# A change to a kernel

A Trainium2 kernel in raw Bass. Each change is traced through the code before it is run; then its result is given, and at the end why.

## The inputs

From the reference program:

~~~python
D_MODEL = 1024
BATCH = 1
SEQ = 256
DEPTH = 2
GRID_W = 64
MEM_LEN = 256
HEAD_DIM = 64
DA_HEADS = 4
DA_VDIM = 2 * HEAD_DIM
DA_QK = DA_HEADS * 2 * HEAD_DIM
DA_V = DA_HEADS * DA_VDIM
Q_BLOCK = 128
NA_HEADS = 8
NA_W = NA_HEADS * HEAD_DIM
NA_WIN_ROWS = 8
NA_WIN_COLS = 16
NA_QCOLS = 16
NA_KCOLS = 32
SC_W = 512
SC_K = 3
N_BRANCH = 3
BRANCH_W = 512
IN_SPLITS = (DA_QK, DA_QK, DA_V, NA_W, NA_W, NA_W, SC_W, SC_W, SC_W, N_BRANCH * D_MODEL)
IN_COLS = 7680
XA_HEADS = 4
XA_DIM = D_MODEL // XA_HEADS
D_FF = 2816
FFN_K = 3
ROPE_THETA = 10000.0
LN_EPS = 1e-5
D_MIX = D_MODEL
GLA_HEADS = 4
GLA_DK = 64
GLA_DV = 128
GLA_QK = GLA_HEADS * GLA_DK
GLA_WIDTH = GLA_HEADS * GLA_DV
GLA_LOWRANK = 16
GLA_TAU = 16.0
GLA_CHUNK = 64
SSD_HEADS = 8
SSD_HEADDIM = 64
SSD_WIDTH = SSD_HEADS * SSD_HEADDIM
SSD_GROUPS = 2
SSD_STATE = 64
SSD_BC = SSD_GROUPS * SSD_STATE
SSD_CONV = 4
SSD_CONV_DIM = SSD_WIDTH + 2 * SSD_BC
SSD_CHUNK = 128
D_FF_2 = 3584
N_EXPERTS = 8
TOP_K = 2
EPS = 1e-6
def setup_inputs(seed=0):
    out = dict(first_inputs(seed))
    for name, value in second_inputs(seed + 1).items():
        if name != "x":
            out[name + "_2"] = value
    return out
def setup_inputs(seed=0):
    import zlib
    import numpy as np
    out = dict(_drawn_inputs(seed))
    spreads = {}
    factors = {'lam_q1': 3.766,
     'lam_q2': 4.191,
     'lam_k2': 5.825,
     'subln_g': 8.0,
     'rpb': 8.0,
     'ffn_conv_b': 7.385,
     'norm1_w_2': 3.745,
     'gla_a_b_2': 5.076,
     'gla_norm_w_2': 8.0,
     'conv_b_2': 6.269,
     'ssd_norm_w_2': 26.762,
     'norm2_w_2': 3.473,
     'final_norm_w_2': 23.072,
     'd_skip_2': 30.057}
    for name, (base, spread) in spreads.items():
        noise = np.random.default_rng([zlib.crc32(name.encode()), seed]).standard_normal(out[name].shape)
        drawn = base * np.exp(spread * noise) if base else spread * noise
        out[name] = __import__('jax').numpy.asarray(drawn.astype(out[name].dtype))
    for name, factor in factors.items():
        out[name] = (out[name] * factor).astype(out[name].dtype)
    return out
~~~

## The kernel

This version passes the check below. Parts that the changes do not touch are left out, as marked.

~~~python
import math
from contextlib import ExitStack, contextmanager
import numpy as np
import concourse.bass as bass
from concourse import mybir
F32 = mybir.dt.float32
F32R = mybir.dt.float32r
ALU = mybir.AluOpType
ACT = mybir.ActivationFunctionType
AX = mybir.AxisListType
P = 128
TOK = 256
D = 1024
KD = D // P
# ... lines 15 to 17 left out
CH = 2048
CW = CH // KD
# ... lines 20 to 22 left out
ETILES = EC // P
# ... lines 24 to 33 left out
    def __init__(self, eng, own, given=()):
        self.eng, self.own, self.last = eng, own, own
        self.here, self.followed = {s.name: 1 for s in given}, set()
    def now(self, sem):
        return self.here.get(sem.name, 0)
    def bump(self, sem, by=1):
        self.followed.add(sem.name)
        self.here[sem.name] = self.here.get(sem.name, 0) + by
    def next(self, sem, by=1):
        self.bump(sem, by)
        return self.now(sem)
    def count(self, sem):
        self.last = sem if sem is not None else self.own
        self.bump(self.last)
        return self.last
# ... lines 49 to 58 left out
C_ID, C_ROT, C_COS, C_SIN, C_TRI, C_BAN, C_DIAG, C_WIN, C_HALF, C_EPS1, C_EPS2, C_ONE, C_IOTA = (
    0, 128, 256, 512, 768, 896, 1024, 1152, 1216, 1218, 1219, 1220, 1221)
C_ALL = C_IOTA + P
A_LNG, A_LNB, A_SUB, A_SCW, A_FF, A_LAM0, A_LAM1, A_LAMV = 0, 24, 48, 49, 61, 149, 150, 151
A_ALL = A_LAMV + 256
B_N1, B_N2, B_ADA, B_AB, B_GN, B_CW, B_CB, B_DTB, B_ALOG, B_DS, B_SN = 0, 8, 16, 64, 66, 67, 91, 97, 105, 113, 117
# ... lines 65 to 95 left out
def program(nc, io):
    w_in, w_branch, w_mix, xa_q, xa_kv, xa_o, ffn_in, ffn_out = (
        io[n] for n in ("w_in", "w_branch", "w_mix_out", "xa_q", "xa_kv", "xa_o", "ffn_w_in", "ffn_w_out"))
    with ExitStack() as ctx:
        def sb(name, *shape, dt=F32):
            return ctx.enter_context(nc.sbuf_tensor(name, [P, *shape], dt))
        def sem(name):
            return ctx.enter_context(nc.semaphore(name))
        def tiles(ap, k):
            return ap.rearrange("p (k t) -> p k t", k=k)
        def spread(ap, k):
            return ap.rearrange("p (o t) -> p o t", o=1).broadcast_to([P, k, ap.shape[1]])
        ring_head = sb("ring_head", 6, CH)
        xT = sb("xT", KD, TOK)
        work = sb("work", 2 * CH)
        yT = tiles(work[:, 0:CH], KD)
        merged = tiles(work[:, CH:2 * CH], KD)
        bias = work[:, 0:3072].rearrange("p (h j c) -> p h j c", h=8, j=6)
        memT = sb("memT", KD, TOK)
        kb = sb("kb", 4, TOK)
# ... lines 116 to 120 left out
        probs = sb("probs", 2, 512)
        const = sb("const", C_ALL)
        ones = sb("ones", P)
# ... lines 124 to 126 left out
        std = sb("std", TOK)
# ... lines 128 to 137 left out
        dta, route, second = (sb(n, 2, 8) for n in ("dta", "route", "second"))
        cumt = sb("cumt", 24)
# ... lines 140 to 148 left out
        with ExitStack() as loads:
            ring_tail = in_scope(loads, "ring_tail", SLOTS - 6, CH)
            with ExitStack() as mixer:
                qa, ka, qb, gb, gc, hc = (in_scope(mixer, n, 4, TOK) for n in ("qa", "ka", "qb", "gb", "gc", "hc"))
                va, vb = (in_scope(mixer, n, 2, 512) for n in ("va", "vb"))
                qhalf = [[in_scope(mixer, f"qhalf{a}{m}", 4, TOK) for m in range(2)] for a in range(2)]
# ... lines 155 to 164 left out
        ident = const[:, C_ID:C_ID + P]
        rot = const[:, C_ROT:C_ROT + P]
        tri = const[:, C_TRI:C_TRI + P]
        half = [const[:, C_HALF + m:C_HALF + m + 1] for m in range(2)]
        eps1, eps2, one = (const[:, c:c + 1] for c in (C_EPS1, C_EPS2, C_ONE))
        banks = ctx.enter_context(nc.psum_tensor("bank", [P, 8, 512], F32))
        bank = [banks[:, b, :] for b in range(8)]
        alr = scores[:, 1, 0:TOK]
        half_kv = probsT[:, :, :, :, :].rearrange("p a b c t -> p (a b c t)")
        qe = [tiles(half_kv[:, 512 * m:512 * m + 512], 2) for m in range(2)]
# ... lines 175 to 182 stand in the diff
        seg = flat[:, CH:2 * CH].rearrange("p (c h t) -> p c h t", c=2, h=8)
        xw = kb[:, 0:2, :].rearrange("p k t -> p (k t)")
        dtraw, dtabs, dt, aexp, wtail = (small[:, c:c + n] for c, n in ((0, 16), (16, 16), (32, 16), (48, 8), (56, 8)))
        logit, best, placef, pair = small[:, 0:16], small[:, 16:32], small[:, 32:48], small[:, 48:56]
        htok = work[:, CH:2 * CH].rearrange("p (t d) -> p t d", t=2)
        ye = memT[:, 4:8, :].rearrange("p k t -> p (k t)")
        select, weigh = (tiles(kb[:, i, :], 2) for i in range(2))
        esilu, eact = flat[:, 0:EC], flat[:, 1024:1024 + EC]
        both = tiles(banks[:, 6:8, :].rearrange("p b c -> p (b c)")[:, 0:EC], ETILES)
# ... lines 192 to 195 left out
        bank_full = [sem(f"bank_full{b}") for b in range(8)]
        bank_free = [sem(f"bank_free{b}") for b in range(8)]
        tensor_step, vector_step, scalar_step, pool_step = (sem(n + "_step") for n in ("tensor", "vector", "scalar", "pool"))
        inputs_in, mem_in, par_in, bias_in, par2_in = (sem(n) for n in ("inputs_in", "mem_in", "par_in", "bias_in", "par2_in"))
        windows_out = sem("windows_out")
        x_ready, y_ready, mean_ready, centred = sem("x_ready"), sem("y_ready"), sem("mean_ready"), sem("centred")
        x_pieces, y_pieces = sem("x_pieces"), sem("y_pieces")
# ... lines 203 to 207 left out
        heads_ready, merged_ready, lam_dot, lam_exp = sem("heads_ready"), sem("merged_ready"), sem("lam_dot"), sem("lam_exp")
# ... lines 209 to 219 left out
            "part_hi", "part_done", "gate_silu", "turn_ready", "turned", "eact_hi_ready", "eact_ready"))
        gather_full, gather_hi, gather_free = sem("gather_full"), sem("gather_hi"), sem("gather_free")
# ... lines 222 to 234 stand in the diff
            return (7 + 2 * c) % SLOTS
        def fills(u):
            return range(4 * (u // 3) + u % 3, 4 * (u // 3) + u % 3 + 1 + u % 3 // 2)
        def gate_rows(k):
            n, br = (k - 12) // 3, (0, 2, 1)[(k - 12) % 3]
# ... lines 240 to 246 stand in the diff
                with f.trip(per):
                    up(1, 2 * i + 1)
# ... lines 249 to 400 left out
        def _(pe):
            f = Follow(pe, tensor_step, free)
            turn, spent = [0], []
            def mm(out, lhsT, rhs, start, stop, done=None, **kw):
                ins = nc.tensor.matmul(out, lhsT, rhs, start=start, stop=stop, **kw)
                if done is not None:
                    ins.then_inc(f.count(done), 1)
                elif spent:
                    ins.then_inc(f.count(w_used[spent.pop()]), 1)
            def chunk(k=KD, n=CW, slot=None, pieces=1):
                s = turn[0] % SLOTS if slot is None else slot
                turn[0] += 1
                pe.wait_ge(w_loaded[s], f.next(w_loaded[s], 16 * pieces))
                return tiles(ring(s)[:, 0:k * n], k), s
            def open_bank(b):
                pe.wait_ge(bank_free[b], f.now(bank_free[b]))
                f.bump(bank_free[b])
            def piece(t, pieces, ready):
                if t == 6:
                    pe.wait_ge(ready, f.next(ready))
                elif t % 2 == 0:
                    pe.wait_ge(pieces, f.next(pieces))
            def by_features(b, x, w, k, done, normed=False):
# ... lines 424 to 430 stand in the diff
                w, s = chunk(k)
                open_bank(b)
                by_features(b, x, w, k, bank_full[b], normed)
                spent.append(s)
            def tokens(b, x):
                w, s = chunk()
                open_bank(b)
                for j in range(2):
                    for t in range(KD):
                        mm(bank[b][:, j * CW:(j + 1) * CW], x[:, t, j * P:(j + 1) * P], w[:, t, :],
                           t == 0, t == KD - 1, bank_full[b] if (j, t) == (1, KD - 1) else None)
                spent.append(s)
# ... lines 443 to 452 left out
            def taken(b):
                pe.wait_ge(bank_free[b], f.now(bank_free[b]))
# ... lines 455 to 533 left out
            for l in range(DEPTH):
                with f.trip(LAYER1):
# ... lines 536 to 650 left out
                    f.bump(x_ready)
                    ffn(FF1 // CW, FFN1_TRIP)
# ... lines 653 to 656 left out
            f.bump(x_ready)
            f.bump(x_pieces, 3)
# ... lines 659 to 684 stand in the diff
                    for j in range(4):
                        ins = nc.tensor.transpose(bank[2 + t][:, j * P:(j + 1) * P], qb[:, j, t * P:(t + 1) * P], ident)
                    ins.then_inc(f.count(bank_full[2 + t]), 1)
# ... lines 688 to 711 stand in the diff
                        h = 2 * j + m
                        for a in range(2):
                            at = m * TOK + a * P
                            mm(bank[j][:, at:at + P], va[:, a, h * P:(h + 1) * P], att[:, a, h, :], True, False,
                               skip_group_check=True)
                            for n in range(max(1, 2 * a), 2 * a + 2):
# ... lines 718 to 767 stand in the diff
                var_piece(3)
                spread_rstd()
                if l == 0:
                    ffn(FF2 // CW, FFN2_TRIP)
                else:
                    w, s = chunk(KD, 8)
                    open_bank(0)
# ... lines 775 to 781 left out
                    for q in range(4):
                        open_bank(4 + q)
                        for i in range(4):
                            ins = nc.tensor.transpose(bank[4 + q][:, i * P:(i + 1) * P],
# ... lines 786 to 885 left out
        def _(dve):
# ... lines 887 to 889 left out
            def pairs(b):
                return tiles(bank[b][:, :], 2)
            def take(b, dst, src=None):
                dve.wait_ge(bank_full[b], f.next(bank_full[b]))
                v.tensor_copy(dst, pairs(b) if src is None else src).then_inc(f.count(bank_free[b]), 1)
# ... lines 895 to 1095 left out
            def rms_gain(l, which, done=None):
                v.scalar_tensor_tensor(gain[:, :], mods[:, l, 24 * which + 8:24 * which + 16], 1.0,
                                       par2[l][:, 8 * which:8 * which + 8], ALU.add, ALU.mult).then_inc(f.count(done), 1)
            def add_gated(l, which, n, b, done):
                for i in range(2):
                    k = 2 * n + i
                    v.scalar_tensor_tensor(xT[:, k, :], pairs(b)[:, i, :], mods[:, l, 24 * which + 16 + k:24 * which + 17 + k],
                                           xT[:, k, :], ALU.mult, ALU.add).then_inc(f.count(done if i else vector_step), 1)
            dve.wait_ge(par2_in, f.next(par2_in, 80))
            for l in range(DEPTH):
                v.tensor_tensor(mods[:, l, :], mods[:, l, :], par2[l][:, B_ADA:B_ADA + 48], ALU.add).then_inc(f.count(vector_step), 1)
            for l in range(DEPTH):
                p2 = par2[l]
# ... lines 1109 to 1121 stand in the diff
                for tap in (3, 2, 1, 0):
                    s = 3 - tap
                    for j in range(6):
                        w = p2[:, B_CW + 6 * tap + j:B_CW + 6 * tap + j + 1]
                        if s == 0:
                            ins = v.tensor_scalar(dst[j], raw[j], w, p2[:, B_CB + j:B_CB + j + 1], ALU.mult, ALU.add)
                        else:
# ... lines 1129 to 1138 stand in the diff
                v.scalar_tensor_tensor(dt, dtraw, 0.0, dtabs, ALU.max, ALU.add).then_inc(f.count(vector_step), 1)
                dve.wait_ge(f.last, f.now(f.last))
                v.scalar_tensor_tensor(dta[:, :, :], tiles(dt, 2), -1.0, spread(aexp, 2), ALU.mult, ALU.mult).then_inc(f.count(dta_ready), 1)
                dve.wait_ge(decay_ln, f.next(decay_ln))
                v.scalar_tensor_tensor(z, z, 0.0, tiles(scores[:, 0, :], 2), ALU.min, ALU.subtract).then_inc(f.count(vector_step), 1)
# ... lines 1144 to 1146 left out
                run = probs[:, 0, :].rearrange("p (n c) -> p n c", c=64)
                zc = z.rearrange("p j (n c) -> p (j n) c", c=64)
                for n in range(8):
                    ins = v.tensor_tensor_scan(run[:, n, :], one.to_broadcast([P, 64]), zc[:, n, :], 0.0, ALU.mult, ALU.add)
                ins.then_inc(f.count(vector_step), 1)
# ... lines 1152 to 1157 stand in the diff
                v.scalar_tensor_tensor(qs, qa[:, 0:2, :], 0.125, grow2, ALU.mult, ALU.mult).then_inc(f.count(vector_step), 1)
                v.tensor_tensor(ke, qa[:, 2:4, :], shrink, ALU.mult).then_inc(f.count(vector_step), 1)
                dve.wait_ge(f.last, f.now(f.last))
                for m in range(2):
# ... lines 1162 to 1210 stand in the diff
                dve.wait_ge(bank_full[1], f.next(bank_full[1]))
                for c in range(2):
# ... lines 1213 to 1246 stand in the diff
                    if l == 0 and n in (1, 2):
                        split_low(n - 1, n - 1)
                rms_gain(l, 1)
                normed(xT, gain, mods[:, l, 24:32] if l == 0 else None)
                if l == 0:
                    dense(lambda p, i: f.bump(gate_full[p]), FF2 // CW, FFN2_TRIP)
                else:
                    take(0, tiles(logit, 2), tiles(bank[0][:, 0:16], 2))
# ... lines 1255 to 1261 left out
                    v.tensor_tensor(pair[:, 0:2], b2[:, :, 1], b2[:, :, 0], ALU.subtract).then_inc(f.count(route_in), 1)
# ... lines 1263 to 1369 left out
        def _(eng):
            f = Follow(eng, scalar_step, free)
            a = nc.scalar
            def take(b, dst, src=None):
                eng.wait_ge(bank_full[b], f.next(bank_full[b]))
                a.copy(dst, tiles(bank[b][:, :], 2) if src is None else src).then_inc(f.count(bank_free[b]), 1)
# ... lines 1376 to 1436 left out
            for _ in range(DEPTH):
                with f.trip(LAYER1):
# ... lines 1439 to 1483 left out
                    for k in range(KD):
                        ins = a.activation(xT[:, k, :], yT[:, k, :], ACT.Identity, bias=par[:, A_LNB + 8 + k:A_LNB + 9 + k])
                    ins.then_inc(f.count(x_ready), 1)
                    def silu_conv(p):
                        eng.wait_ge(conv_ready[p], f.next(conv_ready[p]))
                        a.activation(silu[:, p, :, :], conva[:, p, :, :], ACT.Silu).then_inc(f.count(silu_ready[p]), 1)
# ... lines 1490 to 1492 left out
            def silu_gate(p):
                a.activation(silu[:, p, :, :], tiles(bank[2 * p][:, :], 2), ACT.Silu).then_inc(f.count(silu_ready[p]), 1)
            f.bump(x_ready, -1)
            for l in range(DEPTH):
                if l == 0:
                    norm(eps2, xT, x_ready, False)
                else:
                    norm(eps2, xT, added, True, (0, 2))
                biased(yT, mods[:, l, 0:8], y_pieces, y_ready)
                eng.wait_ge(conv_in, f.next(conv_in))
# ... lines 1503 to 1537 stand in the diff
                if l == 0:
                    biased(x_hi, mods[:, l, 24:32], x_hi_ready, x_hi_ready)
                    dense(silu_gate, FF2 // CW, FFN2_TRIP)
                else:
                    biased(yT, mods[:, l, 24:32], y_pieces, y_ready)
                    eng.wait_ge(route_in, f.next(route_in))
                    a.activation(pair[:, 0:2], pair[:, 0:2], ACT.Exp).then_inc(f.count(pair_exp), 1)
                    for q in range(4):
                        take(4 + q, htok[:, q // 2, 512 * (q % 2):512 * (q % 2) + 512], bank[4 + q][:, :])
                    def high(c, done):
                        kind, step, i = PARTS[c]
                        n = 2 * EC if kind != "down" else D * (min(2 * i + 2, ETILES) - 2 * i)
                        if done > 0:
                            eng.wait_ge(part_done, done)
# ... lines 1552 to 1647 left out
        for at, value in ((B_N1, columns(np.asarray(i["norm1_w_2"])[l])), (B_N2, columns(np.asarray(i["norm2_w_2"])[l])),
                          (B_ADA, columns(np.asarray(i["ada_b_2"])[l])), (B_AB, columns(np.asarray(i["gla_a_b_2"])[l])),
                          (B_GN, columns(np.asarray(i["gla_norm_w_2"])[l])), (B_CW, columns(np.asarray(i["conv_w_2"])[l])),
                          (B_CB, columns(np.asarray(i["conv_b_2"])[l])), (B_DTB, rows(np.asarray(i["dt_bias_2"])[l])),
                          (B_ALOG, rows(np.asarray(i["a_log_2"])[l])),
                          (B_DS, columns(np.repeat(np.asarray(i["d_skip_2"])[l], 64))),
# ... lines 1654 to 1660 left out
def kernel(**inputs):
# ... lines 1662 to 1665 left out
    io = {n: nc.dram_tensor(f"in_{n}", a.shape, F32, kind="ExternalInput").ap() for n, a in arrays.items()}
    io["out"] = nc.dram_tensor("outT", (D, TOK), F32, kind="ExternalOutput").ap()
    io["windows"] = nc.dram_tensor("windows", (DEPTH, 64, 8, 7, 127), F32, kind="Internal").ap()
# ... lines 1669 to 1671 left out
~~~

## The check

Each version is built for the chip and then run in the instruction-level simulator with its race detector on. The run must end, and the outputs must be finite and agree with the reference within bounds. A version can fail by a data race, a semaphore race, a deadlock, NaN or inf, wrong values, a read of memory that it has not written, or a refusal by the build. The simulator fills memory that was never written with NaN and refuses most reads of bytes that still belong to an earlier tile. The race detector takes semaphore waits and drains, with what follows from them, as order. Queue order serves between TensorE's matmuls and transposes, except in the row-tile case below; on another engine it does not order a compute instruction's write after an earlier compute instruction's read, whatever the distance. It also counts as data races, when nothing orders them, two engines on one PSUM bank and 32-partition quadrant, reads included; two matmuls from different row tiles of one tiling mode into one bank and quadrant; and two Pool instructions in which different Q7 cores both read or both write the same 16 partitions, the cores being counted from each operand's start partition. A wait on an engine's compute instruction covers its earlier compute instructions. Most reads of SBUF or PSUM bytes last written under another tensor's name are refused, padding included.

## Change 1, to the kernel above

~~~diff
--- before.py
+++ after.py
@@ -175,8 +175,9 @@
         ke, ktail = (tiles(half_kv[:, c:c + 512], 2) for c in (1024, 1536))
         ktok = [hc[:, 2 * m:2 * m + 2, :] for m in range(2)]
         att = flat[:, 4096:5120].rearrange("p (a h t) -> p a h t", a=2, h=4)
-        states = work[:, 0:768].rearrange("p (n j v) -> p n j v", n=3, j=2)
-        cmg, btok, state = tiles(work[:, 768:1280], 2), work[:, 1280:1408], work[:, 1408:1920]
+        spare = [[qhalf[a][m][:, :, :].rearrange("p k t -> p (k t)") for m in range(2)] for a in range(2)]
+        states = spare[0][0][:, 0:768].rearrange("p (n j v) -> p n j v", n=3, j=2)
+        cmg, btok, state = tiles(spare[0][1][:, 0:512], 2), spare[0][1][:, 512:640], spare[1][0][:, 0:512]
         osq = memT[:, 4:8, :]
         cme = memT[:, 0:4, :].rearrange("p k t -> p (k t)").rearrange("p (h t) -> p h t", h=8)
         cumr, ecum = flat[:, 0:CH], flat[:, 5120:6144]
@@ -222,13 +223,14 @@
         ffn_summed, out_done = sem("ffn_summed"), sem("out_done")
         alr_ready, decay_in, decay_exp, decay_ln, cum_ready, cum_exp, gla_in = (sem(n) for n in (
             "alr_ready", "decay_in", "decay_exp", "decay_ln", "cum_ready", "cum_exp", "gla_in"))
-        normed_sq, normed_std = sem("normed_sq"), sem("normed_std")
+        normed_sq, normed_sum, normed_std, normed_inv, dt_in, gates_in = (sem(n) for n in (
+            "normed_sq", "normed_sum", "normed_std", "normed_inv", "dt_in", "gates_in"))
         conv_in, conv_silu, dt_ln, dta_ready, seg_ready, seg_exp, ssd_in, state_in = (sem(n) for n in (
             "conv_in", "conv_silu", "dt_ln", "dta_ready", "seg_ready", "seg_exp", "ssd_in", "state_in"))
         back_full, back_free, result_full, result_free, part_taken = (sem(n) for n in (
             "back_full", "back_free", "result_full", "result_free", "part_taken"))
-        proj_ready, pair_exp, pair_ready, route_in, chosen_ready, crowd_ready, select_ready, final_step = (sem(n) for n in (
-            "proj_ready", "pair_exp", "pair_ready", "route_in", "chosen_ready", "crowd_ready", "select_ready", "final_step"))
+        pair_exp, pair_ready, route_in, chosen_ready, crowd_ready, select_ready, final_step = (sem(n) for n in (
+            "pair_exp", "pair_ready", "route_in", "chosen_ready", "crowd_ready", "select_ready", "final_step"))
         free = w_used + bank_free + [result_free, down_done]
         block = ctx.enter_context(nc.Block())
         def ada_slot(c):
@@ -240,7 +242,7 @@
             return 8 * br + 2 * n
         def kpn(w):
             return w.rearrange("(k p) n -> p k n", p=P)
-        cuts = [[(1536, 16), (2832, 8)]] + [[(c, CW)] for c in (0, 256, 2064, 2320, 2576, 512, 768, 1024, 1280, 1552, 1808)]
+        cuts = [[(c, CW)] for c in (2064, 2320, 2576)] + [[(1536, 16), (2832, 8)]] + [[(c, CW)] for c in (0, 256, 512, 768, 1552, 1808, 1024, 1280)]
         def ffn_steps(up, down, n, engine, per, f):
             up(0, 0)
             for i in range((n - 1) // 2):
@@ -424,7 +426,7 @@
                 for j in range(2):
                     for t in range(k):
                         if normed and j == 0:
-                            piece(t, x_pieces, x_ready)
+                            piece(t, *((y_pieces, y_ready) if x is yT else (x_pieces, x_ready)))
                         mm(bank[b][:, j * TOK:(j + 1) * TOK], w[:, t, j * P:(j + 1) * P], x[:, t, :],
                            t == 0, t == k - 1, done if (j, t) == (1, k - 1) else None)
             def features(b, x, k=KD, normed=False):
@@ -659,26 +661,37 @@
             for l in range(DEPTH):
                 turn[0] = 0
                 norm_var((0, 2) if l else (4, 6))
+                for b in range(3):
+                    features(b, yT, normed=b == 0)
                 w, s = chunk(KD, 24, pieces=2)
                 open_bank(3)
                 for t in range(KD):
-                    piece(t, y_pieces, y_ready)
                     mm(bank[3][0:16, 0:TOK], w[:, t, 0:16], yT[:, t, :], t == 0, t == KD - 1)
                 for j in range(2):
                     for t in range(KD):
                         mm(bank[3][:, TOK + 8 * j:TOK + 8 * j + 8], yT[:, t, j * P:(j + 1) * P], w[:, t, 16:24],
                            t == 0, t == KD - 1, bank_full[3] if (j, t) == (1, KD - 1) else None)
                 spent.append(s)
-                for b in (0, 1, 2, 3, 0):
+                for b in range(2):
                     features(b, yT)
-                open_bank(1)
+                taken(3)
+                open_bank(2)
                 for j in range(2):
-                    mm(bank[1][:, j * TOK:(j + 1) * TOK], kb[0:16, 2 + l, j * P:(j + 1) * P], alr[0:16, :], True, True,
-                       bank_full[1] if j else None)
-                for b in (2, 3):
-                    tokens(b, yT)
-                for b in range(4):
-                    features(b, yT)
+                    mm(bank[2][:, j * TOK:(j + 1) * TOK], kb[0:16, 2 + l, j * P:(j + 1) * P], alr[0:16, :], True, True,
+                       bank_full[2] if j else None)
+                tokens(6, yT)
+                pe.wait_ge(dta_ready, f.next(dta_ready))
+                open_bank(5)
+                for c in range(2):
+                    mm(bank[5][:, 8 * c:8 * c + 8], tri, dta[:, c, :], True, True)
+                mm(bank[5][:, 16:24], ones[:, :], dta[:, 0, :], True, True, bank_full[5])
+                for q in range(4):
+                    open_bank(q)
+                    for i in range(4):
+                        c, h = q // 2, 4 * (q % 2) + i
+                        mm(bank[q][:, i * P:(i + 1) * P], dta[:, c, h:h + 1].to_broadcast([P, P]), tri, True, True,
+                           bank_full[q] if i == 3 else None)
+                tokens(7, yT)
                 pe.wait_ge(conv_silu, f.next(conv_silu))
                 for t in range(2):
                     open_bank(2 + t)
@@ -688,24 +701,37 @@
                 open_bank(1)
                 nc.tensor.transpose(bank[1][:, 0:P], ka[:, 0, 0:P], ident).then_inc(f.count(bank_full[1]), 1)
                 pe.wait_ge(gla_in, f.next(gla_in))
-                open_bank(1)
+                open_bank(0)
                 for t in range(2):
                     for j in range(2):
-                        ins = nc.tensor.transpose(bank[1][:, (2 * t + j) * P:(2 * t + j + 1) * P], ktail[:, j, t * P:(t + 1) * P], ident)
-                ins.then_inc(f.count(bank_full[1]), 1)
+                        ins = nc.tensor.transpose(bank[0][:, (2 * t + j) * P:(2 * t + j + 1) * P], ktail[:, j, t * P:(t + 1) * P], ident)
+                ins.then_inc(f.count(bank_full[0]), 1)
                 for a in range(2):
                     open_bank(2 + a)
                     for h in range(4):
                         mm(bank[2 + a][:, h * P:(h + 1) * P], ke[:, h // 2, a * P:(a + 1) * P],
                            qe[h % 2][:, h // 2, a * P:(a + 1) * P], True, True, bank_full[2 + a] if h == 3 else None)
-                taken(1)
+                pe.wait_ge(ssd_in, f.next(ssd_in))
+                open_bank(1)
+                for c in range(2):
+                    for g in range(2):
+                        mm(bank[1][:, (2 * c + g) * P:(2 * c + g + 1) * P], ka[:, 0, c * P:(c + 1) * P], cmg[:, g, c * P:(c + 1) * P],
+                           True, True, bank_full[1] if (c, g) == (1, 1) else None)
+                features(6, yT)
+                taken(0)
+                taken(7)
                 for j in range(2):
-                    open_bank(j)
+                    open_bank(4 + j)
                     for n in range(3):
                         for m in range(2):
                             h = 2 * j + m
-                            mm(bank[j][64 * m:64 * m + 64, n * P:(n + 1) * P], ktok[n % 2][:, n // 2, h * 64:h * 64 + 64],
-                               va[:, n // 2, h * P:(h + 1) * P], True, True, bank_full[j] if (n, m) == (2, 1) else None)
+                            mm(bank[4 + j][64 * m:64 * m + 64, n * P:(n + 1) * P], ktok[n % 2][:, n // 2, h * 64:h * 64 + 64],
+                               va[:, n // 2, h * P:(h + 1) * P], True, True, bank_full[4 + j] if (n, m) == (2, 1) else None)
+                pe.wait_ge(state_in, f.next(state_in))
+                open_bank(2)
+                mm(bank[2][:, :], btok, xw, True, True, bank_full[2])
+                features(7, yT)
+                taken(5)
                 for j in range(2):
                     open_bank(j)
                     for m in range(2):
@@ -718,50 +744,61 @@
                                 at = m * TOK + n * 64
                                 mm(bank[j][:, at:at + 64], states[:, n - 1, j, :], qe[m][:, j, n * 64:n * 64 + 64],
                                    False, n == 2 * a + 1, bank_full[j] if (m, n) == (1, 3) else None, skip_group_check=True)
-                pe.wait_ge(normed_sq, f.next(normed_sq))
-                for j in range(2):
-                    open_bank(4 + j)
-                    for m in range(2):
-                        mm(bank[4 + j][:, m * TOK:(m + 1) * TOK], ones[:, :], osq[:, 2 * j + m, :], True, True,
-                           bank_full[4 + j] if m else None)
-                pe.wait_ge(dta_ready, f.next(dta_ready))
-                for q in range(4):
-                    open_bank(q)
-                    for i in range(4):
-                        c, h = q // 2, 4 * (q % 2) + i
-                        mm(bank[q][:, i * P:(i + 1) * P], dta[:, c, h:h + 1].to_broadcast([P, P]), tri, True, True,
-                           bank_full[q] if i == 3 else None)
-                open_bank(0)
-                for c in range(2):
-                    mm(bank[0][:, 8 * c:8 * c + 8], tri, dta[:, c, :], True, True)
-                mm(bank[0][:, 16:24], ones[:, :], dta[:, 0, :], True, True, bank_full[0])
-                pe.wait_ge(ssd_in, f.next(ssd_in))
-                open_bank(1)
-                for c in range(2):
-                    for g in range(2):
-                        mm(bank[1][:, (2 * c + g) * P:(2 * c + g + 1) * P], ka[:, 0, c * P:(c + 1) * P], cmg[:, g, c * P:(c + 1) * P],
-                           True, True, bank_full[1] if (c, g) == (1, 1) else None)
-                pe.wait_ge(state_in, f.next(state_in))
-                open_bank(2)
-                mm(bank[2][:, :], btok, xw, True, True, bank_full[2])
                 pe.wait_ge(pair_ready, f.next(pair_ready))
                 for j in range(2):
-                    open_bank(j)
+                    open_bank(2 + j)
                     for i in range(2):
                         for m in range(2):
                             h = 4 * j + 2 * i + m
                             for c in range(2):
-                                out = bank[j][64 * m:64 * m + 64, i * TOK + c * P:i * TOK + (c + 1) * P]
+                                out = bank[2 + j][64 * m:64 * m + 64, i * TOK + c * P:i * TOK + (c + 1) * P]
                                 mm(out, vb[:, c, h * 64:h * 64 + 64], seg[:, c, h, :], True, c == 0, skip_group_check=True)
                             mm(out, state[:, h * 64:h * 64 + 64], cme[:, h, :], False, True,
-                               bank_full[j] if (i, m) == (1, 1) else None, skip_group_check=True)
+                               bank_full[2 + j] if (i, m) == (1, 1) else None, skip_group_check=True)
+                features(6, yT)
                 pe.wait_ge(normed_sq, f.next(normed_sq))
-                open_bank(4)
-                for j in range(4):
-                    mm(bank[4][:, 0:TOK], ones[:, :], hc[:, j, :], j == 0, j == 3, bank_full[4] if j == 3 else None)
+                for h in range(4):
+                    for t in range(2):
+                        mm(bank[4][:, 2 * h + t:2 * h + t + 1], osq[:, h, t * P:(t + 1) * P], ones[:, 0:1], True, True,
+                           normed_sum if (h, t) == (3, 1) else None)
+                pe.wait_ge(normed_sq, f.next(normed_sq))
+                taken(2)
+                for t in range(2):
+                    for j in range(4):
+                        mm(bank[2][:, t:t + 1], hc[:, j, t * P:(t + 1) * P], ones[:, 0:1], j == 0, j == 3,
+                           normed_sum if (j, t) == (3, 1) else None)
+                pe.wait_ge(normed_inv, f.next(normed_inv))
+                for j in range(2):
+                    open_bank(4 + j)
+                    for i in range(4):
+                        mm(bank[4 + j][:, i * P:(i + 1) * P], std[:, 16 + 4 * j + i:17 + 4 * j + i].to_broadcast([P, P]), ident, True, True,
+                           bank_full[4 + j] if i == 3 else None)
+                pe.wait_ge(normed_inv, f.next(normed_inv))
+                open_bank(3)
+                for t in range(2):
+                    mm(bank[3][:, t * P:(t + 1) * P], std[:, 24 + t:25 + t].to_broadcast([P, P]), ident, True, True,
+                       bank_full[3] if t else None)
+                features(7, yT)
+                def half_out(n, w, tops, begin, done=None):
+                    for t in tops:
+                        for j in range(2):
+                            last = done is not None and (t, j) == (tops[-1], 1)
+                            mm(bank[n][:, j * TOK:(j + 1) * TOK], w[:, t, j * P:(j + 1) * P], merged[:, t, :],
+                               begin and (t, j) == (tops[0], 0), done is not None and t == tops[-1], done if last else None,
+                               skip_group_check=True)
+                pe.wait_ge(merged_ready, f.next(merged_ready))
+                outs = []
+                for n in range(2):
+                    outs.append(chunk())
+                    open_bank(n)
+                    half_out(n, outs[n][0], range(4, 8), True)
                 pe.wait_ge(merged_ready, f.next(merged_ready))
                 for n in range(4):
-                    features(n, merged)
+                    if n < 2:
+                        half_out(n, outs[n][0], range(4), False, bank_full[n])
+                        spent.append(outs[n][1])
+                    else:
+                        features(n, merged)
                     f.bump(bank_free[n], -1)
                     if n:
                         var_piece(n - 1)
@@ -1109,13 +1146,8 @@
                 dve.wait_ge(f.last, f.now(f.last))
                 rms_gain(l, 0)
                 normed(xT, gain)
-                dve.wait_ge(bank_full[3], f.next(bank_full[3]))
-                v.tensor_tensor(tiles(dtraw, 2), tiles(bank[3][:, TOK:TOK + 16], 2), spread(p2[:, B_DTB:B_DTB + 8], 2), ALU.add).then_inc(f.count(vector_step), 1)
-                dve.wait_ge(f.last, f.now(f.last))
-                v.scalar_tensor_tensor(dtabs, dtraw, -1.0, dtraw, ALU.mult, ALU.max).then_inc(f.count(vector_step), 1)
-                v.tensor_copy(alr[0:16, :], bank[3][0:16, 0:TOK]).then_inc(f.count(bank_free[3]), 1)
-                for c, dst in enumerate([qa[:, 0:2, :], qa[:, 2:4, :], hc[:, 0:2, :], hc[:, 2:4, :], kb[:, 0:2, :]]):
-                    take(c % 4, dst)
+                for c, dst in enumerate([hc[:, 0:2, :], hc[:, 2:4, :], kb[:, 0:2, :]]):
+                    take(c, dst)
                 dve.wait_ge(f.last, f.now(f.last))
                 raw = [hc[:, j, :] for j in range(4)] + [kb[:, j, :] for j in range(2)]
                 dst = [qb[:, j, :] for j in range(4)] + [ka[:, j, :] for j in range(2)]
@@ -1129,10 +1161,17 @@
                             ins = v.scalar_tensor_tensor(dst[j][:, s:TOK], raw[j][:, 0:TOK - s], w, dst[j][:, s:TOK], ALU.mult, ALU.add)
                     ins.then_inc(f.count(conv_in if tap == 0 else vector_step), 1)
                     dve.wait_ge(f.last, f.now(f.last))
-                dve.wait_ge(bank_full[1], f.next(bank_full[1]))
+                dve.wait_ge(bank_full[3], f.next(bank_full[3]))
+                v.tensor_tensor(tiles(dtraw, 2), tiles(bank[3][:, TOK:TOK + 16], 2), spread(p2[:, B_DTB:B_DTB + 8], 2), ALU.add).then_inc(f.count(vector_step), 1)
+                dve.wait_ge(f.last, f.now(f.last))
+                v.scalar_tensor_tensor(dtabs, dtraw, -1.0, dtraw, ALU.mult, ALU.max).then_inc(f.count(dt_in), 1)
+                v.tensor_copy(alr[0:16, :], bank[3][0:16, 0:TOK]).then_inc(f.count(bank_free[3]), 1)
+                for c in range(2):
+                    take(c, qa[:, 2 * c:2 * c + 2, :])
+                dve.wait_ge(bank_full[2], f.next(bank_full[2]))
                 z = ka[:, 2:4, :]
                 for j in range(2):
-                    v.tensor_scalar(z[:, j, :], pairs(1)[:, j, :], p2[:, B_AB + j:B_AB + j + 1], None, ALU.add).then_inc(f.count(bank_free[1] if j else vector_step), 1)
+                    v.tensor_scalar(z[:, j, :], pairs(2)[:, j, :], p2[:, B_AB + j:B_AB + j + 1], None, ALU.add).then_inc(f.count(bank_free[2] if j else vector_step), 1)
                 dve.wait_ge(f.last, f.now(f.last))
                 v.scalar_tensor_tensor(tiles(scores[:, 0, :], 2), z, -1.0, z, ALU.mult, ALU.max).then_inc(f.count(decay_in), 1)
                 dve.wait_ge(dt_ln, f.next(dt_ln))
@@ -1152,6 +1191,26 @@
                 dve.wait_ge(f.last, f.now(f.last))
                 v.tensor_tensor(scores[:, 1, :].rearrange("p (n c) -> p n c", c=64), run[:, :, 63:64].broadcast_to([P, 8, 64]), run,
                                 ALU.subtract).then_inc(f.count(cum_ready), 1)
+                dve.wait_ge(conv_silu, f.next(conv_silu))
+                for g in range(2):
+                    v.tensor_scalar(cmg[:, g, :], ka[:, 1, :], half[g], None, ALU.mult).then_inc(f.count(ssd_in if g else vector_step), 1)
+                v.memset(att, 0.0).then_inc(f.count(vector_step), 1)
+                take(5, cumt[:, :], bank[5][:, 0:24])
+                dve.wait_ge(f.last, f.now(f.last))
+                v.scalar_tensor_tensor(wtail, cumt[:, 16:24], float(D), cumt[:, 0:8], ALU.mult, ALU.subtract).then_inc(f.count(vector_step), 1)
+                for q in range(4):
+                    if q < 2:
+                        dve.wait_ge(bank_full[q], f.next(bank_full[q]))
+                        cum = bank[q]
+                    else:
+                        cum = cumr[:, q * 512:(q + 1) * 512]
+                        take(q, cum, bank[q][:, :])
+                        dve.wait_ge(f.last, f.now(f.last))
+                    for i in range(4):
+                        c, h = q // 2, 4 * (q % 2) + i
+                        v.scalar_tensor_tensor(seg[:, c, h, :], cum[:, i * P:(i + 1) * P], cumt[:, 8 * c + h:8 * c + h + 1],
+                                               const[:, C_BAN:C_BAN + P], ALU.subtract, ALU.add).then_inc(
+                                                   f.count(seg_ready if (q, i) == (3, 3) else bank_free[q] if q < 2 and i == 3 else vector_step), 1)
                 dve.wait_ge(cum_exp, f.next(cum_exp))
                 grow2, shrink, tail = tiles(probs[:, 1, :], 2), tiles(scores[:, 0, :], 2), tiles(scores[:, 1, :], 2)
                 qs = tiles(probs[:, 0, :], 2)
@@ -1162,49 +1221,17 @@
                     v.tensor_scalar(qe[m], qs, half[m], None, ALU.mult).then_inc(f.count(vector_step), 1)
                 v.tensor_tensor(ktail, qa[:, 2:4, :], tail, ALU.mult).then_inc(f.count(gla_in), 1)
                 for t in range(2):
-                    take(2 + t, va[:, :, t * CW:(t + 1) * CW])
-                for c, dst in enumerate([gb[:, 0:2, :], gb[:, 2:4, :], gc[:, 0:2, :], gc[:, 2:4, :]]):
-                    take(c, dst)
-                v.memset(att, 0.0).then_inc(f.count(proj_ready), 1)
-                for t in range(2):
                     dve.wait_ge(bank_full[2 + t], f.next(bank_full[2 + t]))
                     v.tensor_tensor(tiles(vb[:, t, :], 8), tiles(bank[2 + t][:, :], 8),
                                     dt[:, 8 * t:8 * t + 8].rearrange("p (h o) -> p h o", o=1).broadcast_to([P, 8, 64]), ALU.mult).then_inc(f.count(bank_free[2 + t]), 1)
                 take(1, btok, bank[1][:, 0:P])
-                dve.wait_ge(bank_full[1], f.next(bank_full[1]))
+                dve.wait_ge(bank_full[0], f.next(bank_full[0]))
                 for m in range(2):
-                    v.tensor_scalar(ktok[m], pairs(1), half[m], None, ALU.mult).then_inc(f.count(bank_free[1] if m else vector_step), 1)
+                    v.tensor_scalar(ktok[m], pairs(0), half[m], None, ALU.mult).then_inc(f.count(bank_free[0] if m else vector_step), 1)
                 allow = const[:, C_DIAG:C_DIAG + P].bitcast(mybir.dt.uint32)
                 for a in range(2):
                     dve.wait_ge(bank_full[2 + a], f.next(bank_full[2 + a]))
                     v.copy_predicated(att[:, a, :, :], spread(allow, 4), tiles(bank[2 + a][:, :], 4)).then_inc(f.count(bank_free[2 + a]), 1)
-                for j in range(2):
-                    dve.wait_ge(bank_full[j], f.next(bank_full[j]))
-                    for n in range(3):
-                        new = bank[j][:, n * P:(n + 1) * P]
-                        if n == 0:
-                            ins = v.tensor_copy(states[:, 0, j, :], new)
-                        else:
-                            at = j * TOK + n * 64 + 63
-                            ins = v.scalar_tensor_tensor(states[:, n, j, :], states[:, n - 1, j, :], probs[:, 1, at:at + 1], new, ALU.mult, ALU.add)
-                        ins.then_inc(f.count(bank_free[j] if n == 2 else vector_step), 1)
-                        dve.wait_ge(f.last, f.now(f.last))
-                for j in range(2):
-                    take(j, merged[:, 2 * j:2 * j + 2, :])
-                dve.wait_ge(f.last, f.now(f.last))
-                v.tensor_tensor(osq, merged[:, 0:4, :], merged[:, 0:4, :], ALU.mult).then_inc(f.count(normed_sq), 1)
-                for q in range(4):
-                    take(q, cumr[:, q * 512:(q + 1) * 512], bank[q][:, :])
-                take(0, cumt[:, :], bank[0][:, 0:24])
-                dve.wait_ge(f.last, f.now(f.last))
-                for c in range(2):
-                    for h in range(8):
-                        at = (8 * c + h) * P
-                        v.scalar_tensor_tensor(seg[:, c, h, :], cumr[:, at:at + P], cumt[:, 8 * c + h:8 * c + h + 1],
-                                               const[:, C_BAN:C_BAN + P], ALU.subtract, ALU.add).then_inc(f.count(vector_step), 1)
-                v.scalar_tensor_tensor(wtail, cumt[:, 16:24], float(D), cumt[:, 0:8], ALU.mult, ALU.subtract).then_inc(f.count(seg_ready), 1)
-                for g in range(2):
-                    v.tensor_scalar(cmg[:, g, :], ka[:, 1, :], half[g], None, ALU.mult).then_inc(f.count(ssd_in if g else vector_step), 1)
                 dve.wait_ge(seg_exp, f.next(seg_exp))
                 v.tensor_tensor(tiles(xw, 8), tiles(vb[:, 0, :], 8), wtail.rearrange("p (h o) -> p h o", o=1).broadcast_to([P, 8, 64]),
                                 ALU.mult).then_inc(f.count(state_in), 1)
@@ -1213,34 +1240,55 @@
                     for g in range(2):
                         s = seg[:, c, 4 * g:4 * g + 4, :]
                         v.tensor_tensor(s, s, spread(bank[1][:, (2 * c + g) * P:(2 * c + g + 1) * P], 4), ALU.mult).then_inc(f.count(bank_free[1] if (c, g) == (1, 1) else vector_step), 1)
+                def grown(g, done):
+                    v.tensor_tensor(cme[:, 4 * g:4 * g + 4, :], tiles(ecum, 8)[:, 4 * g:4 * g + 4, :], spread(cmg[:, g, P:TOK], 4),
+                                    ALU.mult).then_inc(f.count(done), 1)
+                grown(0, vector_step)
+                for j in range(2):
+                    dve.wait_ge(bank_full[4 + j], f.next(bank_full[4 + j]))
+                    for n in range(3):
+                        new = bank[4 + j][:, n * P:(n + 1) * P]
+                        if n == 0:
+                            ins = v.tensor_copy(states[:, 0, j, :], new)
+                        else:
+                            at = j * TOK + n * 64 + 63
+                            ins = v.scalar_tensor_tensor(states[:, n, j, :], states[:, n - 1, j, :], probs[:, 1, at:at + 1], new, ALU.mult, ALU.add)
+                        ins.then_inc(f.count(bank_free[4 + j] if n == 2 else vector_step), 1)
+                        dve.wait_ge(f.last, f.now(f.last))
                 take(2, state, bank[2][:, :])
-                for g in range(2):
-                    v.tensor_tensor(cme[:, 4 * g:4 * g + 4, :], tiles(ecum, 8)[:, 4 * g:4 * g + 4, :], spread(cmg[:, g, P:TOK], 4),
-                                    ALU.mult).then_inc(f.count(pair_ready if g else vector_step), 1)
-                dve.wait_ge(normed_std, f.next(normed_std))
-                v.reciprocal(osq[:, 0:2, :], osq[:, 0:2, :]).then_inc(f.count(vector_step), 1)
+                grown(1, pair_ready)
                 for j in range(2):
-                    dve.wait_ge(bank_full[j], f.next(bank_full[j]))
+                    take(j, merged[:, 2 * j:2 * j + 2, :])
+                dve.wait_ge(f.last, f.now(f.last))
+                v.tensor_tensor(osq, merged[:, 0:4, :], merged[:, 0:4, :], ALU.mult).then_inc(f.count(normed_sq), 1)
+                for j in range(2):
+                    dve.wait_ge(bank_full[2 + j], f.next(bank_full[2 + j]))
                     for i in range(2):
                         t = 2 * j + i
-                        v.scalar_tensor_tensor(merged[:, 4 + t, :], qb[:, t, :], p2[:, B_DS + t:B_DS + t + 1], pairs(j)[:, i, :],
-                                               ALU.mult, ALU.add).then_inc(f.count(bank_free[j] if i else vector_step), 1)
+                        v.scalar_tensor_tensor(merged[:, 4 + t, :], qb[:, t, :], p2[:, B_DS + t:B_DS + t + 1], pairs(2 + j)[:, i, :],
+                                               ALU.mult, ALU.add).then_inc(f.count(bank_free[2 + j] if i else vector_step), 1)
                 dve.wait_ge(f.last, f.now(f.last))
+                dve.wait_ge(gates_in, f.next(gates_in))
                 v.tensor_tensor(merged[:, 4:8, :], merged[:, 4:8, :], gc[:, :, :], ALU.mult).then_inc(f.count(vector_step), 1)
                 dve.wait_ge(f.last, f.now(f.last))
                 v.tensor_tensor(hc[:, :, :], merged[:, 4:8, :], merged[:, 4:8, :], ALU.mult).then_inc(f.count(normed_sq), 1)
-                v.reciprocal(osq[:, 2:4, :], osq[:, 2:4, :]).then_inc(f.count(vector_step), 1)
-                dve.wait_ge(f.last, f.now(f.last))
-                v.scalar_tensor_tensor(merged[:, 0:4, :], merged[:, 0:4, :], p2[:, B_GN:B_GN + 1], osq, ALU.mult, ALU.mult).then_inc(f.count(vector_step), 1)
-                dve.wait_ge(f.last, f.now(f.last))
-                v.tensor_tensor(merged[:, 0:4, :], merged[:, 0:4, :], gb[:, :, :], ALU.mult).then_inc(f.count(vector_step), 1)
-                dve.wait_ge(normed_std, f.next(normed_std))
-                v.reciprocal(std[:, :], std[:, :]).then_inc(f.count(vector_step), 1)
-                dve.wait_ge(f.last, f.now(f.last))
+                for at, n in ((4, 8), (12, 2)):
+                    dve.wait_ge(normed_std, f.next(normed_std))
+                    v.reciprocal(std[:, at + 12:at + 12 + n], std[:, at:at + n]).then_inc(f.count(normed_inv), 1)
+                for j in range(2):
+                    dve.wait_ge(bank_full[4 + j], f.next(bank_full[4 + j]))
+                    v.scalar_tensor_tensor(merged[:, 2 * j:2 * j + 2, :], merged[:, 2 * j:2 * j + 2, :], p2[:, B_GN:B_GN + 1], pairs(4 + j),
+                                           ALU.mult, ALU.mult).then_inc(f.count(bank_free[4 + j]), 1)
+                dve.wait_ge(bank_full[3], f.next(bank_full[3]))
                 for j in range(4):
-                    ins = v.scalar_tensor_tensor(merged[:, 4 + j, :], merged[:, 4 + j, :], p2[:, B_SN + j:B_SN + j + 1], std[:, :],
+                    ins = v.scalar_tensor_tensor(merged[:, 4 + j, :], merged[:, 4 + j, :], p2[:, B_SN + j:B_SN + j + 1], bank[3][:, 0:TOK],
                                                  ALU.mult, ALU.mult)
                 ins.then_inc(f.count(merged_ready), 1)
+                dve.wait_ge(f.last, f.now(f.last))
+                for j in range(2):
+                    dve.wait_ge(gates_in, f.next(gates_in))
+                    m = merged[:, 2 * j:2 * j + 2, :]
+                    v.tensor_tensor(m, m, gb[:, 2 * j:2 * j + 2, :], ALU.mult).then_inc(f.count(merged_ready if j else bank_free[3]), 1)
                 for n in range(4):
                     dve.wait_ge(bank_full[n], f.next(bank_full[n]))
                     add_gated(l, 0, n, n, added)
@@ -1503,35 +1551,43 @@
                 a.activation(qb[:, :, :], qb[:, :, :], ACT.Silu).then_inc(f.count(scalar_step), 1)
                 a.activation(ka[:, 0:2, :], ka[:, 0:2, :], ACT.Silu).then_inc(f.count(conv_silu), 1)
                 a.activation(aexp, par2[l][:, B_ALOG:B_ALOG + 8], ACT.Exp).then_inc(f.count(scalar_step), 1)
+                eng.wait_ge(dt_in, f.next(dt_in))
                 a.activation(dtabs, dtabs, ACT.Exp, scale=-1.0).then_inc(f.count(scalar_step), 1)
                 eng.wait_ge(decay_in, f.next(decay_in))
                 a.activation(scores[:, 0, :], scores[:, 0, :], ACT.Exp, scale=-1.0).then_inc(f.count(scalar_step), 1)
                 eng.wait_ge(f.last, f.now(f.last))
                 a.activation(dtabs, dtabs, ACT.Ln, bias=one).then_inc(f.count(dt_ln), 1)
                 a.activation(scores[:, 0, :], scores[:, 0, :], ACT.Ln, bias=one).then_inc(f.count(decay_ln), 1)
+                a.preload_act_table(ACT.Exp)
+                take(6, va[:, :, 0:CW])
                 eng.wait_ge(cum_ready, f.next(cum_ready))
                 a.activation(probs[:, 1, :], probs[:, 0, :], ACT.Exp).then_inc(f.count(scalar_step), 1)
                 a.activation(scores[:, 0, :], probs[:, 0, :], ACT.Exp, scale=-1.0).then_inc(f.count(scalar_step), 1)
                 a.activation(scores[:, 1, :], scores[:, 1, :], ACT.Exp).then_inc(f.count(cum_exp), 1)
-                a.preload_act_table(ACT.Silu)
-                eng.wait_ge(proj_ready, f.next(proj_ready))
-                a.activation(gb[:, :, :], gb[:, :, :], ACT.Silu).then_inc(f.count(scalar_step), 1)
-                a.activation(gc[:, :, :], gc[:, :, :], ACT.Silu).then_inc(f.count(scalar_step), 1)
-                a.preload_act_table(ACT.Sqrt)
-                for j in range(2):
-                    take(4 + j, osq[:, 2 * j:2 * j + 2, :])
-                eng.wait_ge(f.last, f.now(f.last))
-                a.activation(osq, osq, ACT.Sqrt, bias=eps2, scale=float(D // P)).then_inc(f.count(normed_std), 1)
                 eng.wait_ge(seg_ready, f.next(seg_ready))
                 a.activation(flat[:, CH:2 * CH], flat[:, CH:2 * CH], ACT.Exp).then_inc(f.count(scalar_step), 1)
                 a.activation(ecum, cumr[:, 1024:2048], ACT.Exp).then_inc(f.count(scalar_step), 1)
                 a.activation(wtail, wtail, ACT.Exp).then_inc(f.count(seg_exp), 1)
+                take(7, va[:, :, CW:2 * CW])
+                take(6, gc[:, 0:2, :])
+                take(7, gc[:, 2:4, :])
+                eng.wait_ge(f.last, f.now(f.last))
+                a.preload_act_table(ACT.Silu)
+                a.activation(gc[:, :, :], gc[:, :, :], ACT.Silu).then_inc(f.count(gates_in), 1)
+                take(6, gb[:, 0:2, :])
+                eng.wait_ge(f.last, f.now(f.last))
+                a.activation(gb[:, 0:2, :], gb[:, 0:2, :], ACT.Silu).then_inc(f.count(gates_in), 1)
                 a.preload_act_table(ACT.Sqrt)
-                take(4, std[:, :], bank[4][:, 0:TOK])
+                eng.wait_ge(normed_sum, f.next(normed_sum))
+                a.activation(std[:, 4:12], bank[4][:, 0:8], ACT.Sqrt, bias=eps2, scale=1.0 * D // P).then_inc(f.count(normed_std), 1)
+                eng.wait_ge(normed_sum, f.next(normed_sum))
+                a.activation(std[:, 12:14], bank[2][:, 0:2], ACT.Sqrt, bias=eps2, scale=2.0).then_inc(f.count(normed_std), 1)
+                a.preload_act_table(ACT.Silu)
+                take(7, gb[:, 2:4, :])
                 eng.wait_ge(f.last, f.now(f.last))
-                a.activation(std[:, :], std[:, :], ACT.Sqrt, bias=eps2, scale=2.0).then_inc(f.count(normed_std), 1)
+                a.activation(gb[:, 2:4, :], gb[:, 2:4, :], ACT.Silu).then_inc(f.count(gates_in), 1)
                 if l == 0:
-                    eng.wait_ge(merged_ready, f.now(merged_ready) + 1)
+                    eng.wait_ge(merged_ready, f.now(merged_ready) + 2)
                     split_high(0, 0)
                     split_high(1, 1)
                 norm(eps2, xT, added)
~~~

### Trace

1. Hunks in order.
 - Views: `states`, `cmg`, `btok`, `state` move from `work[:,0:1920]` to `spare`, views of `qhalf[0][0]`, `qhalf[0][1]`, `qhalf[1][0]`.
 - Semaphores: `normed_sum`, `normed_inv`, `dt_in`, `gates_in` added; `proj_ready` removed.
 - `cuts` reordered: conv, a/dt, q/k, va0, va1, then 1552, 1808, 1024, 1280.
 - `by_features` picks `y_pieces, y_ready` when `x is yT`.
 - PE: new order, banks 4 to 7 used, norm sums as columns of banks 4 and 2, `half_out`.
 - DVE: projection, decay, seg, state and norm order changed.
 - ScalarE: takes va, gc and gb from banks 6 and 7, roots in `std[:,4:14]`, waits `merged_ready` + 2.

2. Chunk order against PE use. PE: `features` 0, 1, 2 (three conv cuts), the 24-wide chunk with `pieces=2`, `features` 0, 1 (0, 256), `tokens(6)` (512), `tokens(7)` (768), `features(6)` (1552), `features(7)` (1808), `features(6)` (1024), `features(7)` (1280). That is 12 chunks, and `cuts` has 3+1+8 = 12. DVE previously took gb from the chunks at 1024 and 1280 and gc from 1552 and 1808; ScalarE now takes gc from 6, 7 first, then gb. The contents match. The loader that reads `cuts` is left out; if it treats entry 0 specially that is not visible.

3. Tensor lifetime: are the `qhalf` bytes alive? `qhalf` is entered in `mixer`; the same scope holds `qa`, `gb`, `hc`, all used in this phase. The old `state` in `work` was free of it. `qhalf` is [4, 256] = 1024 floats: `states` needs 768, `cmg`+`btok` 640, `state` 512. All fit. Later tensors over the mixer scope come after this phase as they do for `gb`.

4. yT and `work`. `yT` is `work[:,0:2048]`. The new order reads `yT` until the last `features(7)`, so `states` leaving `work` is needed. `bias` is in the same bytes but belongs to the `LAYER1` loop. `merged` is `work[:,2048:4096]`, disjoint. `osq` is `memT[:,4:8]`, `cme` is `memT[:,0:4]`. `seg` is `flat[2048:4096]`, `att` `flat[4096:5120]`, `ecum` `flat[5120:6144]`, `cumr` `flat[0:2048]`: disjoint.

5. Weights `piece`: `features(b, yT, normed=b == 0)` waits pieces at t = 0, 2, 4 and `y_ready` at 6, for j = 0 only. The old code waited in the 24-chunk's t loop, the same counts. `x is yT` holds, as `yT` is one Python object passed through.

6. Bank 3 and open counts. PE opens 3 for the small chunk and writes partitions 0-15 and the dt columns. DVE reads both, `alr` copy counts `bank_free[3]`. `taken(3)` waits `f.now(bank_free[3])` after `open_bank` bumped it, so `alr` is written before the matmul that reads it. The dtraw read is earlier on DVE, and DVE itself waited on it.
 Bank 2: z reads, freed by the j = 1 op. PE then opens 2 for the cumulative matmuls: `taken` order fits.

7. DVE against PE for a cycle. DVE: takes 0, 1, 2; conv; bank 3; takes 0, 1; bank 2; `dt_ln`; `dta`; scan; `cum_ready`; `conv_silu`; `cmg`; `take(5)`; banks 0-3. PE: after the z matmul, `tokens(6)`, waits `dta_ready`, bank 5, banks 0-3, `tokens(7)`, `conv_silu`, transposes into 2, 3, which need q = 2, 3 taken. No cycle. ScalarE: `conv_in`, `dt_in`, `decay_in`, `dt_ln`, `decay_ln`, `take(6)`, `cum_ready`, `seg_ready`, `take(7)`. `conv_silu` comes before `dt_in`. Both PE and DVE wait `conv_silu`; `next` is per engine. `f.next` semantics allow many waiters.

8. `seg_ready` is raised on q = 3. The `wtail` op is earlier on DVE, so a wait covers it. Each later `dve.wait_ge(f.last…)` after a take orders `cumr`. For q = 0 the seg op reads `cumt`: `take(5)` then a wait, so landed. `cumr[:,0:1024]` is no longer written; its readers here are only seg for q >= 2 and `ecum` from `cumr[:, 1024:2048]`. Good: q = 2, 3 cover it. The bank 0, 1 frees use the i = 3 op, which covers the earlier three.
 Does `att` memset conflict with `flat` users? `att`'s earlier readers are the prior layer's PE matmuls, ordered by `bank_full` long before.

9. `std`. `norm` elsewhere uses `std`; now columns 4-13 hold roots, 16-25 inverses: (4,8) writes `std[:,16:24]`, (12,2) writes `std[:,24:26]`. PE reads `16+4j+i` = 16..23 and 24, 25. Column 2h+t of bank 4: j, i → index 4j+i = 2h+t with h = 2j+i//2, so tile `pairs(4+j)` [i', t] is head 2j+i'. Matches merged[2j:2j+2].
 Is out[m, n] = sum over p of std[p]·ident[p, n] = std[n] on every m? Yes. Scale: bank 4 sums `osq` by ones over 128 features; `1.0 * D // P` = 1024.0 // 128 = 8.0, the old `float(D // P)`. If `ones` holds 1/1024, 8 gives the mean of 128, and 2.0 gives that of 512.

10. Does writing `std` race with earlier use? `norm(eps2, xT…)` writes `std` from ScalarE and DVE reads it in `normed`; or PE spreads it by `spread_rstd`. ScalarE's write here follows `normed_sum`, which PE raises after DVE's `normed_sq`, after `normed`. Closed. PE's late reads of `std` precede `bank_full[3]`, `merged_ready`, then norm.

11. Banks at the norm sums. PE writes bank 4 without `open_bank`: does it know bank 4 is free? Bank 4 was last read by DVE's states ops, n = 2, freeing `bank_free[4]`. The PE waits `normed_sq`, raised by DVE after the states ops and after a DVE wait, so ordered. Bank 4 is not bumped. ScalarE then reads bank 4 on `normed_sum`; PE rewrites bank 4 after `normed_inv`, raised by DVE after `normed_std`, which ScalarE raised by that read. Closed transitively. `open_bank(4)` waits a value already met.
 Bank 2: `taken(2)` waits DVE's merged read. ScalarE reads `bank[2][:,0:2]`; next write is `features(2, merged)` much later, after `merged_ready`, after the second `normed_inv`. Closed.
 In bank 4, columns with start and stop both True: each clears the bank's written bits, not data. In bank 2, t outer, j inner: accumulation finishes before t = 1 starts. Closed.

12. Two `normed_sum` waits on ScalarE: increments from PE only, in order; PE's second needs `normed_sq` 2. The first `then_inc` and second share one engine. `normed_std`: single raiser.

13. Banks 4/5 before: `taken(5)` before the o matmuls waits states j = 1 (bank 5), which covers j = 0 as earlier DVE work. `states` n read by PE is therefore landed. `taken(7)` covers va1, and `take(6)` earlier on ScalarE covers va0. `taken(0)` waits `ktok`. Bank 1 in `open_bank(1)` for ssd after btok.
 `open_bank(4)` at first: did the preceding `norm_var((4, 6))` leave 4 in use? It uses 4, 6 for l = 0. `spread_rstd` uses an unseen bank; the reads precede `yT` in any event.

14. DVE state order: `grown(0, …)` reads `ecum`, covered by `seg_exp`; it writes `cme` in `memT[:,0:4]`. `take(2, state)` and `grown(1, pair_ready)`: `pair_ready` covers `state`, seg products. PE waits `pair_ready` after the o matmuls, while DVE takes 0 and 1 after it. Closed. PE `open_bank(2)` for state: bank 2 previously att copy; fine. `open_bank(3)` free from att.

15. `hc` hazard: `ktok` is in `hc`, rewritten by `hc = merged²`; PE's ktok reads precede `bank_full[4+j]`, awaited. `hc` conv raw inputs die before `ktok`, with DVE waits between. `xw` and raw share `kb[:,0:2]`: ordered by DVE waits.
 `probs[:,1,at]` is read by DVE states: ScalarE overwrites it only in a later layer.

16. half_out: first pass t = 4..7, start only at (4, 0). The j = 1 matmul at t = 4 has start False. The start clears the bits of the whole bank, so j = 1 overwrites and both halves then accumulate. The second pass comes after `merged_ready` 2, when `merged[:,0:4]` is multiplied by `gb`. `w_used` pops happen on the next matmul without `done`. Closed.

17. DVE in-place writes: `merged[:,4:8]` is read by the `hc` op, then rewritten; the second `normed_std` wait lies between, and it follows `normed_sq`. The same holds for `merged[:,0:4]`. Each operand pair has at most one PSUM tensor, as VectorE needs.

18. Semaphore counts across engines. `here` belongs to each `Follow`, and `take` waits `f.next(bank_full[b])`, which in the mixer does not count another engine's takes. In the old loop ScalarE consumed every filling of bank 4 (`take(4 + j, osq…)`, `take(4, std…)`) and bank 5 (one); DVE consumed banks 0-3. Now DVE consumes bank 5 three times (cumt, states, rstd) and bank 4 twice per layer, by `f.next(bank_full[4 + j])` and `take(5, cumt…)`. Does ScalarE still wait on those? Yes: at l = 1, `take(4 + q, htok…)` covers banks 4-7. No ScalarE bump of `bank_full[4]` or `[5]` is added.

19. Numbers: let ScalarE's count equal the true value N on entering l = 1 (the l = 0 feed-forward trip, whose body is left out, can only restore equality there). The l = 1 mixer raises `bank_full[4]` to N+2 and `bank_full[5]` to N'+3. ScalarE then waits N+1 and N'+1, both already met; the htok transposes raise them to N+3 and N'+4. If the trip restores nothing, the shortfall is larger. Banks 6 and 7 stay right, since ScalarE makes those takes.

20. Does another line order it? ScalarE waits `route_in`, which DVE raises from the logits in bank 0. PE issues the transposes into bank `4 + q` after the logits matmul, so `route_in` does not cover them. The y and norm waits are earlier still. ScalarE therefore reads banks 4 and 5 while TensorE may be writing them. The Trainium skill's PSUM page makes concurrent access to one bank and quadrant a collision.

21. Weighing: the rest of the reordering closes on printed lines, while steps 18 to 20 leave the bank 4 and 5 copies into `htok` unordered with the transposes. Stale values could follow, but the unordered access comes first. The forecast is a data race on PSUM in the second layer, with the hidden trip code as the only doubt.

Verdict before the run: it fails with a data race (chance of passing: 14 in 100).

### Result

The version failed with a data race.

~~~text
PsumBankConflict: PSUM bank conflict (core 0): Activation READ(bank) and the earlier PE WRITE(bank) both use PSUM bank 4, partitions 0-31, and nothing orders them: the earlier instruction is PE instruction #8548 and engine Activation is only synchronized with PE instructions through #8544.
Prior Instruction I-12208 :  PE Matmult out=[dt.float32@bank_set+2432:[[4096, 128], [1, 128]]] in=[dt.float32@const_set:[[1349, 128], [1, 128]], dt.float32@work_set+768:[[4096, 128], [1, 128]]] start_tensor_calc=True stop_tensor_calc=True is_transpose=True tile_size=(128, 128) tile_position=(0, 0)  update:S[bank_full4]++1
Current Instruction I-28914 : ACT TensorCopy wait:S[bank_full4]>=23 out=[dt.float32@work_set+2048:[[4096, 128], [1, 512]]] in=[dt.float32@bank_set+2048:[[4096, 128], [1, 512]]]  update:S[bank_free4]++1
~~~

## Trying a fix

Steps 18 to 20 found it: Activation's `bank_full4` >= 23 is the `htok` copy, already met, so it stays synchronized through PE #8544 while transpose #8548 writes bank 4. The repair tried here makes ScalarE count the fillings DVE now consumes: two of bank 4, three of bank 5, per layer.

~~~diff
--- before.py
+++ after.py
@@ -1587,4 +1587,6 @@
                 eng.wait_ge(f.last, f.now(f.last))
                 a.activation(gb[:, 2:4, :], gb[:, 2:4, :], ACT.Silu).then_inc(f.count(gates_in), 1)
+                for b, n in ((4, 2), (5, 3)):
+                    f.bump(bank_full[b], n)
                 if l == 0:
                     eng.wait_ge(merged_ready, f.now(merged_ready) + 2)
~~~

ScalarE again carries the mixer's fillings of banks 4 and 5, so each `htok` copy waits for its own four transposes. A count too high would deadlock, but PE raises exactly two and three per layer. The remaining doubt is the left-out expert code: DVE's counts of banks 6 and 7 omit ScalarE's three takes per layer, which matters only if a left-out DVE line waits on those semaphores. Chance of passing: 82 in 100.

The patched version passed the check.

The run confirms that the two bumps cure the fault: each later ScalarE wait on banks 4 and 5 counts the mixer's fillings, and the program waits only where it needed to; nothing of the change is given up. It was not run on a chip. DVE's counts of banks 6 and 7, which omit ScalarE's three takes of each per layer, were left alone; the pass shows no fault from them in the simulator.

## Why change 1 failed

The rule comes from the code's own counters: `take` waits `f.next(bank_full[b])`, so an engine that takes from a bank must have counted every earlier filling of it, whoever read it, unless something else orders the read. Before the change ScalarE's own takes, `take(4 + j, osq…)` and `take(4, std…)`, kept its counts of banks 4 and 5 in step through the mixer. After it, DVE takes the mixer's fillings of both banks, and the norm sums that ScalarE reads arrive on `normed_sum`, so nothing advances ScalarE's counts there.

A chip could be harmed: ScalarE could copy stale data, and by the Trainium skill's PSUM page a TensorE write at the same time as a ScalarE read in one bank and quadrant raises `PSUM_COLLISION`, mostly with wrong data read.

The trace in hindsight. Steps 18 to 20 decided it, and they hold.

Step 8 says "ordered by `bank_full` long before" of `att`'s earlier readers in the prior layer, which is unproved for layer 0, where there is no prior layer of this loop.

Steps 2, 13 and 19 rest on left-out lines: the loader, the earlier use of bank 4, and the l = 0 trip. The result does not settle the last: by step 19 the wait is too low whether or not the trip restored ScalarE's count. The pass of the patched version settles the first two for the simulator.

To carry over. When a change moves the reading of a PSUM bank from one engine to another, or adds fillings that another engine reads, in code that counts semaphores per engine, recount that bank's fillings for each engine that waits on the bank later, up to its next wait there.
